# A change to a kernel

A Trainium2 kernel in Tile. Each change is traced through the code before it is run; then its result is given, and at the end why.

## The inputs

From the reference program:

~~~python
D_MODEL = 1024
BATCH = 1
SEQ = 512
DEPTH = 2
GRID_W = 64
CTX_LEN = 256
Q_BLOCK = 128
ROPE_THETA = 10000.0
EPS = 1e-6
N_MOD = 6
N_BRANCH = 3
CONV_DIM = 512
CONV_WIDTH = 31
MLA_HEADS = 8
MLA_Q_RANK = 384
MLA_KV_RANK = 256
MLA_NOPE = 64
MLA_ROPE = 32
MLA_V = 64
MLA_QK = MLA_NOPE + MLA_ROPE
GQA_HEADS = 8
GQA_KV_HEADS = 2
GQA_HEAD_DIM = 64
GQA_GROUP = GQA_HEADS // GQA_KV_HEADS
D_FF = 2816
FFN_CONV_WIDTH = 3
MLA_SCALE = MLA_QK ** -0.5
GQA_SCALE = GQA_HEAD_DIM ** -0.5
SECTION_WIDTHS = (2 * CONV_DIM, MLA_Q_RANK, MLA_KV_RANK, MLA_ROPE,
                  GQA_HEADS * GQA_HEAD_DIM, GQA_KV_HEADS * GQA_HEAD_DIM, GQA_KV_HEADS * GQA_HEAD_DIM,
                  N_BRANCH * D_MODEL)
IN_COLS = 2 * CONV_DIM + MLA_Q_RANK + MLA_KV_RANK + MLA_ROPE + (GQA_HEADS + 2 * GQA_KV_HEADS) * GQA_HEAD_DIM + N_BRANCH * D_MODEL
kernel_name = 'hybrid_conv_mla_gqa_dit_trunk'
~~~

The reference program's inputs, by name, type and shape:

~~~text
x: float32 [1, 512, 1024]
c: float32 [1, 1024]
ctx: float32 [1, 256, 1024]
c_ctx: float32 [1024]
w_mod: float32 [2, 1024, 6144]
b_mod: float32 [2, 6144]
g_norm1: float32 [2, 1024]
g_norm2: float32 [2, 1024]
w_in: float32 [2, 1024, 5536]
b_gate: float32 [2, 3072]
conv_dw_w: float32 [2, 31, 512]
conv_dw_b: float32 [2, 512]
conv_ln_g: float32 [2, 512]
conv_ln_b: float32 [2, 512]
w_conv_out: float32 [2, 512, 1024]
g_q_a: float32 [2, 384]
w_q_b: float32 [2, 384, 768]
g_kv_a: float32 [2, 256]
w_kv_b: float32 [2, 256, 1024]
g_mla_q: float32 [2, 96]
g_mla_k: float32 [2, 96]
w_mla_o: float32 [2, 512, 1024]
g_gqa_q: float32 [2, 64]
g_gqa_k: float32 [2, 64]
w_gqa_o: float32 [2, 512, 1024]
w_out: float32 [2, 1024, 1024]
w_up: float32 [2, 1024, 5632]
ffn_dw_w: float32 [2, 3, 5632]
ffn_dw_b: float32 [2, 5632]
w_down: float32 [2, 2816, 1024]
~~~

## The kernel

This version passes the check below. Parts that the changes do not touch are left out, as marked.

~~~python
from collections import deque
from contextlib import ExitStack
import concourse.bass as bass
import concourse.tile as tile
from concourse import mybir
from concourse._compat import with_exitstack
F32 = mybir.dt.float32
F32R = mybir.dt.float32r
I32 = mybir.dt.int32
AF = mybir.ActivationFunctionType
ALU = mybir.AluOpType
AX = mybir.AxisListType
L, D, NX, NCTX = 2, 1024, 512, 256
T = NX + NCTX
KD = D // 128
CW, CD = 31, 512
NH = 8
QK, NOPE, ROPE = 96, 64, 32
DFF = 2816
KF = DFF // 128
GROUPS = [6, 6, 5, 5]
# ... lines 22 to 28 stand in the diff
V_BMOD, V_GN1, V_GN2, V_BG = 0, 48, 56, 64
V_CW, V_CB, V_LG, V_LB = 88, 212, 216, 220
V_GQA, V_GKVA, V_FW, V_FB, V_N = 224, 227, 229, 361, 405
G_MQ, G_MK, G_GQ, G_GK = 0, 96, 192, 256
XS, CS = (0, NX, 0), (NX, NCTX, 1)
XA, XB = (0, NX // 2, 0), (NX // 2, NX // 2, 0)
class Step:
    def __init__(self, blocks, fn, budget):
        self.blocks, self.fn, self.budget = blocks, fn, budget
class Feeder:
    def __init__(self, blocks, load, split):
        self.blocks, self.load, self.split = blocks, load, split
        self.n_load = self.n_split = self.n_take = self.n_done = 0
        self.raw, self.ready = {}, {}
        self.hold = 0
    def feed(self):
        moved = True
        while moved:
            moved = False
            if self.n_load < len(self.blocks) and len(self.raw) < RAW_BUFS:
                self.raw[self.n_load] = self.load(self.blocks[self.n_load])
                self.n_load += 1
                moved = True
            if self.n_split < self.n_load:
                if not self.blocks[self.n_split][2]:
                    self.n_split += 1
                    moved = True
                elif self.hold is None and len(self.ready) < SPLIT_BUFS:
                    self.ready[self.n_split] = self.split(self.blocks[self.n_split], self.raw.pop(self.n_split))
                    self.n_split += 1
                    moved = True
    def take(self, n):
        self.feed()
        r = []
        for i in range(self.n_take, self.n_take + n):
            r.append(self.ready[i] if self.blocks[i][2] else self.raw[i])
        self.n_take += n
        return r
    def release(self):
        if self.n_done < self.n_take:
            i = self.n_done
            (self.ready if self.blocks[i][2] else self.raw).pop(i)
            self.n_done += 1
            self.feed()
@with_exitstack
def trunk_kernel(ctx: ExitStack, tc: tile.TileContext, x_t, ctx_t, cc, vec, grow, ident, rope,
                 w_mod, w_a, w_gq, w_kkv, w_gate, w_qb, w_kvb, w_br, w_o, w_up, w_dn, out):
    nc = tc.nc
    uid = [0]
    def nm(s):
        uid[0] += 1
        return f"{s}_{uid[0]}"
    const = ctx.enter_context(tc.tile_pool(name="const", bufs=1))
    rawp = ctx.enter_context(tc.tile_pool(name="rawp", bufs=RAW_BUFS))
    hip = ctx.enter_context(tc.tile_pool(name="hip", bufs=SPLIT_BUFS))
    lop = ctx.enter_context(tc.tile_pool(name="lop", bufs=SPLIT_BUFS))
    bigp = ctx.enter_context(tc.tile_pool(name="bigp", bufs=BIG_BUFS))
    pp = ctx.enter_context(tc.tile_pool(name="pp", bufs=HALF_BUFS))
    smp = ctx.enter_context(tc.tile_pool(name="smp", bufs=12))
    psp = ctx.enter_context(tc.tile_pool(name="psp", bufs=8, space=bass.MemoryType.PSUM))
    drp = ctx.enter_context(tc.tile_pool(name="drp", bufs=1, space=bass.MemoryType.DRAM))
    ctx.enter_context(tc.manual_schedule())
    def big(s, dt=F32):
        return bigp.tile([128, T], dt, tag="big", name=nm(s))
    def half(s, dt=F32):
        return pp.tile([128, 512], dt, tag="half", name=nm(s))
    def small(s):
        return smp.tile([128, 48], F32, tag="sm", name=nm(s))
    def psum(s):
        return psp.tile([128, 512], F32, tag="ps", name=nm(s))
    def dram(s, shape, dt=F32):
        return drp.tile(shape, dt, name=nm(s))
    mm = nc.tensor.matmul
    dma = nc.sync.dma_start
    act = nc.scalar.activation
    V, P = nc.vector, nc.gpsimd
    def cpA(o, i, scale=1.0):
        act(out=o, in_=i, func=AF.Copy, scale=scale)
    def cpV(o, i):
        V.tensor_copy(out=o, in_=i)
    def tt(e, o, a, b, op):
# ... lines 110 to 125 left out
    kr = const.tile([128, 6, ROPE], F32, name="kr")
# ... lines 127 to 134 left out
    def add(blocks, fn, budget=(0, 0)):
# ... lines 136 to 155 left out
    bgq, cvq = deque(), deque()
    def pump(bv, bp):
        while bgq and bv > 0:
            x = bgq.popleft()
            if x is None:
                break
            x[1]()
            bv -= x[0]
        while cvq and bp > 0:
            c, fn = cvq.popleft()
            fn()
            bp -= c
# ... lines 168 to 207 left out
    def bcast(o, r, t0, nt):
        for s0 in range(0, nt, 4):
            p = psum("bc")
            n = min(4, nt - s0)
            for t in range(n):
                mm(p[:, t * 128:(t + 1) * 128], lhsT=r[:, s0 + t:s0 + t + 1].to_broadcast([128, 128]),
# ... lines 214 to 229 left out
    class Norm:
# ... lines 231 to 243 left out
        def apply(self, ci, ks=range(KD)):
            l = self.l
            c0, n, s = self.chunks[ci]
            c = slice(c0, c0 + n)
# ... lines 248 to 296 left out
    def mod_tail(l, r, m):
# ... lines 298 to 300 left out
        tt(V, mods[l][:, r * 16:(r + 1) * 16, :].rearrange("p (j c) s -> p j c s", j=4),
           q.rearrange("p (c j x) -> p j c x", c=4, j=4)[:, :, :, 0:2],
           vm[l][:, V_BMOD + r * 16:V_BMOD + (r + 1) * 16].rearrange("p (j c) -> p j c", j=4)
           .unsqueeze(3).to_broadcast([128, 4, 4, 2]), ALU.add)
        if r in (0, 2):
# ... lines 306 to 308 left out
            stt(am[l][i][:], mods[l][:, o:o + 8, :], 1.0,
                vm[l][:, g:g + 8].unsqueeze(2).to_broadcast([128, 8, 2]), ALU.add, ALU.mult)
    def mod_step(l, r, kt, now=False):
        def fn(b):
            if kt == 0:
                mod_ps[0] = psum("mod")
            p = mod_ps[0]
            for j in range(4):
                mm(p[32 * j:32 * j + 32, :], lhsT=cs[:, kt, :], rhs=b[j // 2][:, (j % 2) * 512:(j % 2 + 1) * 512],
                   start=(kt == 0), stop=(kt == KD - 1), tile_position=(0, 32 * j))
            if kt == KD - 1:
                m = half("mrow")
                cpA(m[:], p[:])
                if now:
                    mod_tail(l, r, m)
                    feeder.hold = None
                else:
                    bgq.append(None)
                    bgq.append((0.5, lambda: mod_tail(l, r, m)))
# ... lines 328 to 363 left out
    def layer(l):
# ... lines 365 to 381 left out
        def late_loads(_):
            dma(gg[:], grow[l:l + 1, :].to_broadcast([128, 320]))
            tt(V, gg[:, G_MQ:G_MQ + NOPE], gg[:, G_MQ:G_MQ + NOPE], gg[:, G_MK:G_MK + NOPE], ALU.mult)
            st["rp"] = big("rp")
            dma(st["rp"][:], rope)
# ... lines 387 to 393 left out
        def glu_a(j, pa):
            sg, y, acc = st.pop("sg"), big("y"), big("acc")
            onpool = j in (1, 2)
            for p, s in pa:
                c = slice(s[0], s[0] + s[1])
# ... lines 399 to 402 left out
                def fn():
                    d = i - CW // 2
                    w = vcol(V_CW + j * CW + i)
                    tmp = big("ct") if onpool else None
                    for s in qseg:
                        a0, a1 = s[0] + max(0, -d), s[0] + s[1] - max(0, d)
                        if tmp is None:
                            stt(acc[:, a0:a1], y[:, a0 + d:a1 + d], w, acc[:, a0:a1], ALU.mult, ALU.add)
                        else:
                            cpA(tmp[:, a0:a1], y[:, a0 + d:a1 + d], w)
                            tt(P, acc[:, a0:a1], acc[:, a0:a1], tmp[:, a0:a1], ALU.add)
                return fn
            cost = nT / 768.0 * (1.9 if onpool else 1.06)
            (cvq if onpool else bgq).extend((cost, tap(i)) for i in range(CW) if i != CW // 2)
# ... lines 417 to 438 left out
        def latent(k, key, segs, gcol, blk):
            def fn(b):
                pz = [(psum("z"), s) for s in segs]
                gemm(pz, ktiles(b[0], 0, KD), st["H"])
                hi, lo = big("zh", F32R), big("zl", F32R)
                g = vcol(gcol + k)
                if k == 0:
                    st[key + "ss"] = SumSq()
                    st[key] = []
                for p, s in pz:
                    c = slice(s[0], s[0] + s[1])
                    act(out=hi[:, c], in_=p[:, 0:s[1]], func=AF.Copy, scale=g)
                    stt(lo[:, c], p[:, 0:s[1]], g, f(hi[:, c]), ALU.mult, ALU.subtract)
                st[key + "ss"].add([(p[:, 0:s[1]], s[0], s[1]) for p, s in pz])
                st[key].append((hi, lo))
# ... lines 454 to 459 left out
        def tok(wsrc, nb, kper, ncols, nt, evac, pre=None, tb=None):
            acc = {}
            for bi in range(nb):
                def fn(b, bi=bi):
                    H = st["H"]
                    hi, lo = b[0]
                    if bi == 0:
                        acc["p"] = [psum("tk") for _ in range(nt)]
                    if bi == 1 and pre:
                        pre()
                    kk = [k for k in range(bi * kper, min(KD, (bi + 1) * kper))]
                    for t in range(nt):
                        p, tc_ = acc["p"][t], slice(t * 128, (t + 1) * 128)
                        for i, k in enumerate(kk):
                            w = slice(i * ncols, (i + 1) * ncols)
                            hh, hl = H[k][0][:, tc_], H[k][1][:, tc_]
                            for q, (a, ww) in enumerate(((hh, hi[:, w]), (hh, lo[:, w]), (hl, hi[:, w]))):
                                mm(p[:, 0:ncols], lhsT=a, rhs=ww, start=(k == 0 and q == 0),
                                   stop=(k == KD - 1 and q == 2))
                        if bi == nb - 1:
                            evac(t, p)
# ... lines 481 to 496 left out
        def rope_kr():
            rp = st["rp"].rearrange("p (t c) -> p t c", c=192)
            q4, tmp = ROPE // 4, half("rt")
            tv = tmp[:, 0:4 * ROPE].rearrange("p (t a b e) -> p t a b e", t=4, a=2, b=2)
            v = kr[:, 0:4, :]
            v5 = v.rearrange("p t (a b e) -> p t a b e", a=2, b=2)
            s5 = rp[:, :, ROPE:2 * ROPE].rearrange("p t (a b e) -> p t a b e", a=2, b=2)
# ... lines 504 to 506 left out
            tt(P, v, v, rp[:, :, 0:ROPE], ALU.mult)
            tt(P, v, v, tmp[:, 0:4 * ROPE].rearrange("p (t e) -> p t e", t=4), ALU.add)
        def rope_tok(e, v, nh, dim, t, off):
# ... lines 510 to 517 left out
            for a in range(2):
                for bb in range(2):
                    tt(e, tv[:, :, a, bb, :], v5[:, :, a, 1 - bb, :],
                       s4[:, a, bb, :].unsqueeze(1).to_broadcast([128, nh, q4]), ALU.mult)
            tt(e, v, v, c.unsqueeze(1).to_broadcast([128, nh, dim]), ALU.mult)
# ... lines 523 to 546 left out
        def q_post():
# ... lines 548 to 550 left out
                def fn():
                    if t == 0:
                        ss[0] = small("qss")
                    head_ss(st["Q"][t].rearrange("p (h e) -> p h e", h=8), 8, QK, ss[0][:, t * 8:t * 8 + 8])
                return fn
            def b():
                r3 = small("rqb")
                cpV(r3[:, 0:n].rearrange("p (t h) -> p t h", h=8),
                    st["rqa"][:, 0:nq].unsqueeze(2).to_broadcast([128, nq, 8]))
# ... lines 560 to 565 left out
            def c(t):
                def fn():
                    qv = st["Q"][t].rearrange("p (h e) -> p h e", h=8)
                    for h in range(8):
                        stt(qv[:, h, :], qv[:, h, :], y[0][:, t * 8 + h:t * 8 + h + 1], gg[:, G_MQ:G_MQ + QK],
                            ALU.mult, ALU.mult)
                    if t < 4:
                        rope_tok(V, qv[:, :, NOPE:QK], 8, ROPE, t, 0)
                return fn
            bgq.extend((0.9, a(t)) for t in range(nq))
            bgq.append((3.4, b))
            bgq.extend((2.8, c(t)) for t in range(nq))
            g_post()
        def g_post():
            for (c0, nh, g0, ts_) in ((512, 2, G_GK, 6), (0, 8, G_GQ, nq)):
# ... lines 581 to 585 left out
                    def fn():
                        if t == 0:
                            ss[0] = small("gss")
                        head_ss(view(t), nh, 64, ss[0][:, t * nh:(t + 1) * nh])
# ... lines 590 to 594 left out
                def c(t, nh=nh, g0=g0, y=y, view=view):
                    def fn():
                        qv = view(t)
                        for h in range(nh):
                            stt(qv[:, h, :], qv[:, h, :], y[0][:, t * nh + h:t * nh + h + 1], gg[:, g0:g0 + 64],
                                ALU.mult, ALU.mult)
                        if t < 4:
                            rope_tok(V, qv, nh, 64, t, 64)
                    return fn
                bgq.extend((0.1 + 0.07 * nh, a(t)) for t in range(ts_))
                bgq.append((2.6, b))
                bgq.extend((0.38 * nh, c(t)) for t in range(ts_))
            def gv_split():
                vg = []
                for i in range(3):
                    a = big("vg", F32R)
                    for e in range(2):
# ... lines 612 to 616 left out
                        cpA(v3[:, :, 64:65], ones[:, 0:2].unsqueeze(2))
# ... lines 618 to 622 left out
        def ln_start(_):
# ... lines 624 to 636 left out
            def c(j):
                def fn():
                    for p, s in z["pm"]:
                        cc_ = slice(s[0], s[0] + s[1])
                        stt(acc[j][:, cc_], p[:, 0:s[1]], -1.0 / CD, acc[j][:, cc_], ALU.mult, ALU.add)
                    z["ss"].add([(acc[j][:, s[0]:s[0] + s[1]], s[0], s[1]) for s in qseg])
                return fn
# ... lines 644 to 649 left out
                def fn():
                    a_, sg = acc[j], [half("lsg") for _ in qseg]
                    hi, lo = big("ch", F32R), big("cl", F32R)
                    stt(a_[:, :nT], a_[:, :nT], vcol(V_LG + j), z["rb"][:, :nT], ALU.mult, ALU.mult)
                    for (c0, n, i), t in zip(qseg, sg):
                        act(out=t[:, 0:n], in_=a_[:, c0:c0 + n], func=AF.Sigmoid, bias=vcol(V_LB + j))
                        stt(a_[:, c0:c0 + n], a_[:, c0:c0 + n], vcol(V_LB + j), t[:, 0:n], ALU.add, ALU.mult)
                    cpA(hi[:, :nT], a_[:, :nT])
                    tt(P, lo[:, :nT], a_[:, :nT], f(hi[:, :nT]), ALU.subtract)
                    z["o", j] = hi, lo
                return fn
            def spill(j):
                def fn():
                    for i, t in enumerate(z.pop(("o", j))):
                        dma(cv_d[l][j][i][:, :nT], f(t[:, :nT]))
                return fn
            bgq.append((2.6, a))
            bgq.extend((None, None))
            bgq.append((0.1, b))
            bgq.extend((2.1, c(j)) for j in range(4))
            bgq.extend((None, None))
            bgq.append((2.6, d))
            bgq.extend((None, None))
            bgq.append((0.1, e))
            for j in range(4):
                if j > 1:
                    bgq.append((0, spill(j - 2)))
                bgq.append((2.0, g(j)))
            bgq.extend([None, (0, spill(2)), None, (0, spill(3))])
# ... lines 679 to 682 left out
        def gate(i):
            br, m = i % 3, i // 3
            def fn(b):
                gate_spill()
                pz = [(psum("gt"), s) for s in qseg]
                gemm(pz, ktiles(b[0], 0, KD), st["H"])
                for p, s in pz:
                    o = half("go")
                    act(out=o[:, 0:s[1]], in_=p[:, 0:s[1]], func=AF.Sigmoid, bias=vcol(V_BG + br * KD + m))
                    st["gs"].append((gate_d[l][m][br][:, s[0]:s[0] + s[1]], o[:, 0:s[1]]))
                if not (bgq or cvq or st.get("ln")):
                    st["ln"] = True
                    ln_start(None)
            add([W(w_gate[l, br * KD + m], 1024)], fn, bud)
        for i in range(24):
            gate(i)
            if i < 22:
                bg_step()
        def attn_pre(_):
            st.pop("H"), st.pop("ln")
            gate_spill()
        add([], attn_pre)
        def kvproj(b):
            A = Attention()
            st["A"] = A
            A.prologue(0)
            st.pop("gv")()
            kva, r = st.pop("kva"), st["rkva"]
            K = [big("km") for _ in range(6)]
            VT = []
            for t in range(6):
                pk, pv = psum("pk"), psum("pv")
                for p, c0 in ((pk, 0), (pv, 512)):
                    for k in range(2):
                        hh, hl = kva[k][0][:, t * 128:(t + 1) * 128], kva[k][1][:, t * 128:(t + 1) * 128]
                        hi, lo = b[k]
                        for q, (a, w) in enumerate(((hh, hi), (hh, lo), (hl, hi))):
                            mm(p[:], lhsT=a, rhs=w[:, c0:c0 + 512], start=(k == 0 and q == 0),
                               stop=(k == 1 and q == 2))
                cpA(K[t].rearrange("p (h e) -> p h e", h=8)[:, :, 0:NOPE], pk.rearrange("p (h e) -> p h e", h=8))
                if t % 2 == 0:
                    vc_ = big("vc", F32R)
                va = big("va", F32R)
                v3 = va[:, 0:520].rearrange("p (h e) -> p h e", e=65)
                p3 = pv.rearrange("p (h e) -> p h e", e=64)
                act(out=v3[:, :, 0:64], in_=p3, func=AF.Copy, scale=r[:, t:t + 1])
                cpA(v3[:, :, 64:65], ones[:, 0:8].unsqueeze(2))
                stt(va[:, 520:712].rearrange("p (h e) -> p h e", e=64), p3[:, 0:3, :], r[:, t:t + 1],
                    f(v3[:, 0:3, 0:64]), ALU.mult, ALU.subtract)
                o = 320 * (t % 2)
                stt(vc_[:, o:o + 320].rearrange("p (h e) -> p h e", e=64), p3[:, 3:8, :], r[:, t:t + 1],
                    f(v3[:, 3:8, 0:64]), ALU.mult, ALU.subtract)
                VT.append((va, vc_, o))
                A.prologue(t + 1)
            st["K"], st["VT"] = K, VT
            k_post()
        add([W(w_kvb[l, k], 1024) for k in range(2)], kvproj)
        def k_post():
            K, r = st["K"], st["rkva"]
            z = {}
            def a(t):
                def fn():
                    if t == 0:
                        z["ss"] = small("kss")
                    head_ss(K[t].rearrange("p (h e) -> p h e", h=8)[:, :, 0:NOPE], 8, NOPE,
                            z["ss"][:, t * 8:t * 8 + 8])
                return fn
            def b():
                sr, sq = small("krs"), half("krq")
                z["sr"] = sr
                sv = sq[:, 0:192].rearrange("p (t e) -> p t e", t=6)
                act(out=sv, in_=kr[:], func=AF.Square)
                V.tensor_reduce(out=sr[:, 0:6], in_=sv, axis=AX.X, op=ALU.add)
                tt(P, kr[:], kr[:], gg[:, G_MK + NOPE:G_MK + QK].unsqueeze(1).to_broadcast([128, 6, ROPE]), ALU.mult)
                rope_kr()
                st.pop("rp")
            def b1():
                r3, s3, v = small("rkb"), small("skb"), small("kv")
                z["r3"], z["v"], sr = r3, v, z["sr"]
                cpV(r3[:].rearrange("p (t h) -> p t h", h=8), r[:, 0:6].unsqueeze(2).to_broadcast([128, 6, 8]))
                cpV(s3[:].rearrange("p (t h) -> p t h", h=8), sr[:, 0:6].unsqueeze(2).to_broadcast([128, 6, 8]))
                tt(V, v[:], z["ss"][:], r3[:], ALU.mult)
                tt(V, v[:], v[:], r3[:], ALU.mult)
                tt(V, v[:], v[:], s3[:], ALU.add)
                V.tensor_scalar(v[:], v[:], 1.0 / QK, EPS, op0=ALU.mult, op1=ALU.add)
            def b2():
                z["yr"] = small("kyr")
                tt(V, z["yr"][:], z["y"][:], z["r3"][:], ALU.mult)
            def c(t):
                def fn():
                    kv = K[t].rearrange("p (h e) -> p h e", h=8)
                    tt(P, kv[:, :, 0:NOPE], kv[:, :, 0:NOPE],
                       z["yr"][:, t * 8:t * 8 + 8].unsqueeze(2).to_broadcast([128, 8, NOPE]), ALU.mult)
                    tt(P, kv[:, :, NOPE:QK], kr[:, t, :].unsqueeze(1).to_broadcast([128, 8, ROPE]),
                       z["y"][:, t * 8:t * 8 + 8].unsqueeze(2).to_broadcast([128, 8, ROPE]), ALU.mult)
                return fn
            bgq.extend((0.6, a(t)) for t in range(6))
            bgq.extend([(0.6, b), (0.8, b1)] + rsqrt_parts(z, 48) + [(0.2, b2)])
            bgq.extend((0.4, c(t)) for t in range(6))
        def transp(dst, src, t0, n, rows):
            p = psum("tp")
            for i in range(n):
                nc.tensor.transpose(p[0:rows, i * 128:(i + 1) * 128], src(t0 + i), idn[:])
            dst(p, slice(t0 * 128, (t0 + n) * 128), n * 128)
        class Head:
            def max_rows(self, t):
                w, k = self.maxq(t)
                if t in (0, 4):
                    self.m2 = small("mx2")
                for i, (c0, n) in enumerate(((0, 512), (512, 256)) if t < 4 else ((512, 256),)):
                    p = psum("mx")
                    mm(p[:, 0:n], lhsT=w, rhs=k[:, c0:c0 + n], start=True, stop=True)
                    o = 2 * (t % 4) + i
                    V.tensor_reduce(out=self.m2[:, o:o + 1], in_=p[:, 0:n], axis=AX.X, op=ALU.max)
                if t == 3:
                    self.mcat(True)
                if t == 5:
                    self.mcat(False)
            def mcat(self, x):
                mx = mxs[0 if x else 1]
                n = 4 if x else 2
                mv = mx.rearrange("p (a b) -> p a b", b=32)[:, 0:n, 0]
                m3 = self.m2[:, 0:2 * n].rearrange("p (a b) -> p a b", b=2)
                if x:
                    tt(V, mv, m3[:, :, 0], m3[:, :, 1], ALU.max)
                else:
                    cpV(mv, m3[:, :, 0])
            def fin(self, x):
                mx = mxs[0 if x else 1]
                p = psum("mt")
                nc.tensor.transpose(p[:, 0:128], mx[:], idn[:])
                for i in range(4 if x else 2):
                    c0 = (0 if x else 512) + i * 128
                    cpA(self.mrow(slice(c0, c0 + 128)), p[32 * i:32 * i + 1, 0:128], -1.0)
        class GHead(Head):
            scale = GQA_SCALE
            def __init__(self, h):
                self.idx = self.h = h
                self.kv = h // 4
            def trans_a(self):
                h, kv = self.h, self.kv
                if h % 4 == 0:
                    kk, kl = big("kk", F32R), big("kl", F32R)
                    def ksrc(t):
                        return st["gt"][t][:, 512 + 64 * kv:576 + 64 * kv]
                    def kdst(p, c, n):
                        cpA(kk[0:64, c], p[0:64, 0:n])
                        tt(V, kl[0:64, c], p[0:64, 0:n], f(kk[0:64, c]), ALU.subtract)
                        cpV(kk[64:128, c], f(kk[0:64, c]))
                    transp(kdst, ksrc, 0, 4, 64)
                    transp(kdst, ksrc, 4, 2, 64)
                    dma(f(kl[64:65, :]), ones_d)
                    st["gk"] = kk, kl
                self.kk, self.kl = st["gk"]
            def trans_b(self):
                h = self.h
                qs, q2 = big("qs", F32R), big("q2", F32R)
                self.qs, self.q2 = qs, q2
                def src(t):
                    return st["gt"][t][:, 64 * h:64 * h + 64]
                def dst(p, c, n):
                    cpA(qs[0:64, c], p[0:64, 0:n])
                    tt(V, qs[64:128, c], p[0:64, 0:n], f(qs[0:64, c]), ALU.subtract)
                    cpV(q2[0:64, c], f(qs[0:64, c]))
                transp(dst, src, 0, 4, 64)
                if not last:
                    transp(dst, src, 4, 2, 64)
            def maxq(self, t):
                return self.qs[:, t * 128:(t + 1) * 128], self.kk
            def mrow(self, c):
                return self.q2[64:65, c]
            def passes(self, kc, qc):
                return ((self.kk[:, kc], self.qs[:, qc]), (self.kl[0:65, kc], self.q2[0:65, qc]))
            def v(self, t):
                a, o = st["vg"][t]
                kv = self.kv
                return a[:, o + 65 * kv:o + 65 * kv + 65], a[:, o + 130 + 64 * kv:o + 194 + 64 * kv]
        class MHead(Head):
            scale = MLA_SCALE
            def __init__(self, h):
                self.idx, self.h = h + 8, h
            def mk(self, srct, hi, lo, nt):
# ... lines 865 to 872 left out
            def trans_a(self):
                self.kh, self.kl = big("kh", F32R), big("kl", F32R)
                dma(f(self.kh[96:97, :]), ones_d)
                self.mk(st["K"], self.kh, self.kl, 6)
# ... lines 877 to 891 left out
        class Attention:
# ... lines 893 to 912 left out
            def score(self, hd, u):
                t, x = u
                p = psum("st")
                if x:
                    ops = hd.passes(slice(t * 128, t * 128 + 128), slice(0, 512))
                    for i, (a, b) in enumerate(ops):
                        mm(p[:], lhsT=a, rhs=b, start=(i == 0), stop=(i == len(ops) - 1))
                else:
                    for e in range(2):
                        ops = hd.passes(slice((4 + e) * 128, (5 + e) * 128), slice(512, 768))
# ... lines 923 to 935 left out
            def pv(self, hd, u, pr):
# ... lines 937 to 950 left out
                else:
                    o = psum("oc")
                    for e in range(2):
                        vh, vl = hd.v(4 + e)
                        c = slice(e * 256, (e + 1) * 256)
# ... lines 956 to 966 left out
            def norm2(self, h):
# ... lines 968 to 971 left out
                dma(self.rb[h][0:64, :nT], sd[1:2, :nT].to_broadcast([64, nT]))
# ... lines 973 to 980 left out
            def quick_b(self, h):
                o, u, r = 64 * (h % 2), self.U.pop(h), self.rc.pop(h)
                if h % 2 == 0:
                    self.pr[h // 2] = u
                pr = self.pr[h // 2]
                for c0, n, _ in qseg:
                    p = psum("nb")
                    for t in range(n // 128):
                        w = c0 // 128 + t
                        mm(p[0:64, t * 128:(t + 1) * 128], lhsT=r[:, w:w + 1].to_broadcast([128, 64]), rhs=idn[:],
                           start=True, stop=True)
                    tt(V, pr[o:o + 64, c0:c0 + n], u[0:64, c0:c0 + n], p[0:64, 0:n], ALU.mult)
            def norm3(self, h):
                o, u = 64 * (h % 2), self.U.pop(h)
                if h % 2 == 0:
                    self.pr[h // 2] = u
                tt(V, self.pr[h // 2][o:o + 64, :nT], u[0:64, :nT], self.rb.pop(h)[0:64, :nT], ALU.mult)
            def norm4(self, h):
                if h % 2 == 0:
                    return
                j, pr = h // 2, self.pr.pop(h // 2)
                hi, lo = big("oh", F32R), big("ol", F32R)
                cpV(hi[:, :nT], pr[:, :nT])
                tt(V, lo[:, :nT], pr[:, :nT], f(hi[:, :nT]), ALU.subtract)
                if h < 8:
                    dma(og_d[l][j][0][:, :nT], f(hi[:, :nT]))
                    dma(og_d[l][j][1][:, :nT], f(lo[:, :nT]))
                else:
                    st["om"].append((hi, lo))
            def reload(self, n):
                q = st.setdefault("rl", [(k, d, j, i) for k, d in (("cvo", cv_d), ("ogo", og_d)) for j in range(4)
                                         for i in range(2)])
                for _ in range(min(n, len(q))):
                    k, d, j, i = q.pop(0)
                    t = big("rel", F32R)
                    dma(f(t[:, :nT]), d[l][j][i][:, :nT])
                    lst = st.setdefault(k, [])
                    if i == 0:
                        lst.append([t])
                    else:
                        lst[-1].append(t)
            def run(self, _):
                nu = len(self.units)
                seq = [(h, i) for h in range(16) for i in range(nu)]
                prs = {}
                for g in range(len(seq) + LAG):
                    h, i = seq[g] if g < len(seq) else (16, g - len(seq))
                    hd = self.heads[h] if h < 16 else None
                    nx = self.heads[h + 1] if h + 1 < 16 else None
                    if nx and i == nu - 1:
                        nx.fin(True)
                    if hd:
                        prs[g] = self.score(hd, self.units[i])
                    if g >= LAG:
                        ph, pi = seq[g - LAG]
                        self.pv(self.heads[ph], self.units[pi], prs.pop(g - LAG))
                    n2 = self.heads[h + 2] if h + 2 < 16 else None
                    if nx:
                        if i < 4:
                            nx.max_rows(i)
                    if n2 and i == nu - 3:
                        n2.trans_a()
                    if n2 and i == nu - 2:
                        n2.trans_b()
                    if hd and not last:
                        if i == 0:
                            hd.max_rows(4)
                        if i == 1:
                            hd.max_rows(5)
                        if i == 3:
                            hd.fin(False)
                    if hd:
                        self.low(self.units[i], prs[g])
                    if 2 <= h < 16:
                        if last and i == 0:
                            self.norm2(h - 2)
                        if i == (3 if last else 2) and not (last and h == 15):
                            self.norm3(h - 2)
                        if i == (4 if last else 3) and not (last and h == 15):
                            self.norm4(h - 2)
                    if last and h == 16 and i == 0:
                        self.norm3(13)
                    if last and h == 16 and i == 2:
                        self.norm4(13)
                    if not last and 1 <= h < 15 and i == nu - 1:
                        self.norm2(h - 1)
                    if h < 6 and i in (1, 3, 5):
                        pump(0.5, 0)
                    if h == 6 and i == 0:
                        while bgq:
                            pump(1e9, 0)
                    if h == 8 and i == LAG:
                        for k in ("gt", "vg", "gk"):
                            st.pop(k)
                    if h == 13 and i == nu - 1:
                        st.pop("Q"), st.pop("K")
                    if (h == 13 and i == nu - 1) or h in (14, 15):
                        self.reload(1 if h == 15 or 1 < i < nu - 1 else 2)
                    if h == 15 and i == nu - 2:
                        self.quick_a(14)
                    if h == 15 and i == nu - 1:
                        self.quick_b(14)
                    if h == 16 and i == 1:
                        gates_a(0)
                        gates_b(0)
                st.pop("VT"), st.pop("rl")
                self.heads = None
        add([], lambda b: st["A"].run(b))
        def gates_a(m):
            r = {}
            for br in (0, 2):
                r[br, 0] = half("gx")
                dma(r[br, 0][:], gate_d[l][m][br][:, 0:512])
            if not last:
                t = half("gc")
                for i, br in enumerate((0, 2)):
                    r[br, 1] = t[:, i * 256:(i + 1) * 256]
                    dma(r[br, 1], gate_d[l][m][br][:, 512:768])
            st["ga", m] = r
        def gates_b(m):
            r = {(1, 0): half("gx")}
            dma(r[1, 0][:], gate_d[l][m][1][:, 0:512])
            if not last:
                r[1, 1] = half("gc")
                dma(r[1, 1][:, 0:256], gate_d[l][m][1][:, 512:768])
            st["gb", m] = r
        def merge_a(m):
            def fn(b):
                if m == 0:
                    st["mg"] = []
                if m + 1 < KD:
                    gates_a(m + 1)
                if m > 0:
                    gates_b(m)
                g = st.pop(("ga", m))
                tot = big("mt")
                for i, (br, acts) in enumerate(((0, st["cvo"]), (2, st["ogo"]))):
                    pss = [(psum("bx"), s) for s in qseg]
                    gemm(pss, ktiles(b[0], 4 * i, 4), acts)
                    if (m, i) == (0, 0):
                        st["A"].quick_a(15)
                    tmp = tot if i == 0 else big("mu")
                    for p, s in pss:
                        c = slice(s[0], s[0] + s[1])
                        tt(V, tmp[:, c], p[:, 0:s[1]], g[br, s[2]][:, 0:s[1]], ALU.mult)
                tt(P, tot[:, :nT], tmp[:, :nT], tot[:, :nT], ALU.add)
                st["tot", m] = tot
                if m == KD - 1:
                    st.pop("cvo"), st.pop("ogo")
            add([W(w_br[l, m, :, 0:1024], 1024)], fn)
        def merge_b(m):
            def fn(b):
                g = st.pop(("gb", m))
                tot, tmp = st.pop(("tot", m)), big("mu")
                pss = [(psum("bx"), s) for s in qseg]
                gemm(pss, ktiles(b[0], 0, 4), st["om"])
                hi, lo = big("mh", F32R), big("ml", F32R)
                for p, s in pss:
                    c = slice(s[0], s[0] + s[1])
                    tt(V, tmp[:, c], p[:, 0:s[1]], g[1, s[2]][:, 0:s[1]], ALU.mult)
                    tt(V, tot[:, c], tmp[:, c], tot[:, c], ALU.add)
                    cpA(hi[:, c], tot[:, c])
                    tt(V if m == 7 else P, lo[:, c], tot[:, c], f(hi[:, c]), ALU.subtract)
                st["mg"].append((hi, lo))
                if m >= KD - 2:
                    X = st.setdefault("X", [])
                    for k in range(4 * (m - KD + 2), 4 * (m - KD + 3)):
                        t = big("x")
                        if l == 0:
                            dma(t[:, 0:NX], x_t[k * 128:(k + 1) * 128, :])
                            dma(t[:, NX:T], ctx_t[k * 128:(k + 1) * 128, :])
                        else:
                            dma(t[:, :nT], x_d[k][:, :nT])
                        X.append(t)
                if m == 0:
                    warm(AF.Silu)
                if m == KD - 1:
                    st.pop("om")
                    st["nn"] = Norm(l, 1, st["X"], n2seg)
# ... lines 1160 to 1171 left out
        def update(m, pss, gcol):
            for p, s in pss:
                c = slice(s[0], s[0] + s[1])
# ... lines 1175 to 1178 left out
                def fn(b):
                    acts = st[key][:nk]
                    pz = [[(psum("pz"), s) for s in qseg] for _ in range(2)]
                    ws = [ktiles(b[i], 0, nk) for i in range(2)]
                    for i in range(2):
                        gemm(pz[i], ws[i], acts, range(nk - 1))
                    for i in range(2):
                        gemm(pz[i], ws[i], acts, [nk - 1])
                        feeder.release()
                        update(m + i, pz[i], gcol)
                        if norm:
                            st[norm].square(m + i, [0, 1])
                        after(m + i)
                    if m + 2 == KD:
                        on_end()
                add([W(wsrc(m + i), nk * 128) for i in range(2)], fn)
            def quad(m):
                def fn(b):
                    acts = st[key][:nk]
                    ws = [ktiles(b[i], 0, nk) for i in range(4)]
                    N = st[norm]
                    for ci, s in enumerate(segs):
                        for i in range(4):
                            pz = [(psum("pz"), s)]
                            gemm(pz, ws[i], acts)
                            update(m + i, pz, gcol)
                            N.square(m + i, [ci])
                            if ci == 1:
                                after(m + i)
                                if i == 0:
                                    N.sums(0)
                                if i == 1:
                                    N.spread(0)
                                    N.apply(0, range(2))
                                if i == 2:
                                    N.apply(0, range(2, 4))
                                if i == 3:
                                    N.apply(0, range(4, KD))
                                feeder.release()
                    on_end()
# ... lines 1219 to 1230 left out
        def ffn_half(j, i, pz):
            acc = big("fc")
            o = V_FW + 3 * (j + i * KF)
            for p, s in pz:
                c = slice(s[0], s[0] + s[1])
# ... lines 1236 to 1256 left out
                def fn(b):
                    n2 = st["nn"]
                    tiles, full = [], []
                    for i in range(4):
                        if last:
                            p = psum("up")
                            tiles.append([(p[:, s[0]:s[0] + s[1]], s) for s in n2seg])
                            full.append([(p, XS)])
                        else:
                            full.append([(psum("up"), s) for s in qseg])
                            tiles.append(full[-1])
                    def done(i):
                        (ffn_a if i % 2 else ffn_g)(i // 2, full[i])
                    first_quad(b, n2, tiles, done)
                    st["H2"] = n2.H
                    st.pop("nn")
# ... lines 1273 to 1275 left out
                    def fn(b):
                        pz = [(psum("up"), s) for s in qseg]
                        gemm(pz, ktiles(b[0], 0, KD), st["H2"])
                        (ffn_a if i else ffn_g)(j, pz)
# ... lines 1280 to 1321 left out
    for s in steps:
        b = feeder.take(len(s.blocks))
        pump(*s.budget)
# ... lines 1325 to 1327 left out
def _prep(i):
# ... lines 1329 to 1335 left out
    o = np.cumsum([0, 2 * CD, 384, 256, ROPE, 512, 128, 128, 3 * D])
# ... lines 1337 to 1352 left out
    for dim in (ROPE, NOPE):
# ... lines 1354 to 1361 left out
    a["rope"] = np.concatenate(tabs, axis=1).astype(np.float32).reshape(4, 128, 192).transpose(1, 0, 2).reshape(128, 768)
# ... lines 1363 to 1379 left out
_ORDER = ["x_t", "ctx_t", "cc", "vec", "grow", "ident", "rope", "w_mod", "w_a", "w_gq", "w_kkv", "w_gate",
# ... lines 1381 to 1400 left out
~~~

## The check

Each version is built for the chip and then run in the instruction-level simulator with its race detector on. The run must end, and the outputs must be finite and agree with the reference within bounds. A version can fail by a data race, a semaphore race, a deadlock, NaN or inf, wrong values, a read of memory that it has not written, or a refusal by the build. The simulator fills memory that was never written with NaN and refuses most reads of bytes that still belong to an earlier tile. Tile gives a tile its slot at its first write; tiles of one tag take their slots in the order in which the code first writes them, while other ready work may be reordered; a deadlock over slots is found when the kernel is built.

## Change 1, to the kernel above

~~~diff
--- before.py
+++ after.py
@@ -22,7 +22,7 @@
 EPS = 1e-6
 MLA_SCALE = QK ** -0.5
 GQA_SCALE = NOPE ** -0.5
-RAW_BUFS, SPLIT_BUFS, BIG_BUFS, HALF_BUFS = 4, 4, 41, 12
+RAW_BUFS, SPLIT_BUFS, BIG_BUFS, HALF_BUFS = 4, 4, 40, 14
 LAG = 5
 POOL_LO = (2, 5)
 DVE_HI, DVE_LO = (0,), (5,)
~~~

### Trace

1. The diff has one hunk, the constants line. `BIG_BUFS` goes from 41 to 40 and `HALF_BUFS` from 12 to 14. This touches pool `bigp` (tag "big", [128, 768] 4-byte, 3072 B per partition) and pool `pp` (tag "half", [128, 512], 2048 B). No shape, index, semaphore or PSUM bank is edited.

2. Space. `bigp` goes from 125952 to 122880 B and `pp` from 24576 to 28672 B, so growth is 1024 B. The weight pools, taking 1024 fp32 columns, are 12 × 4096 = 49152 B. `smp` is 12 × 192 = 2304 B. These sum to 203008 B. The Trainium skill gives about 208 KiB usable, leaving about 9,800 B for `const`. Visible constants include two `vm` of 256 B, `gg` 1280, `kr` 768, `idn` 512, two `mxs` of 512, `mods`, `am` and `cs`. Part of `const` is left out, so no exact total can be formed. A refusal is possible but not shown.

3. Halves. Two more slots only loosen the "half" tag; no index depends on the count. This closes.

4. Does any point need 41 live big tiles? The candidate is layer 0 attention, with nT = 768. Held throughout the early GQA heads:
   - `st["Q"]`, 6 (768 columns each; allocation left out, only `big` fits).
   - `K = [big("km") for _ in range(6)]`, 6.
   - `st["gt"]`, 6, until head 7's `trans_b`.
   - `va`, 6, and `vc_`, 3.
   - `vg`, 3.

   The total is 30. Each group of four heads adds `kk, kl`, and each head adds `qs, q2`.

5. First trips. There are seven units (six x, one context), so `nu` = 7. At h = 1, i = 6 the count is 30, one `gk` pair, `qs/q2` for heads 1's successors (4), `U(0)`, `rb(0)` and perhaps `rp`, giving 39. It fits in 40.

6. h = 2. At i = 4, `n2.trans_a()` is head 4, so `h % 4 == 0` makes new `kk, kl` while heads 2 and 3 still read the old pair. Live: 30 + 4 + 4 (`qs/q2` of 2 and 3) + `U(1)` + `pr[0]` (head 0's U, kept by `norm3`) = 40. At i = 5, `trans_b` asks for two more, 42 in program order. Is that already a deadlock? `cpA(qs...)` waits on ScalarE, but TensorE can go on to the score of (2, 6), whose operands exist and which needs only a PSUM slot. That releases head 2's pair. The question closes for both 41 and 40.

7. h = 2, i = 6. After that score: 30 + 4 `gk` + 4 (`qs/q2` of heads 3 and 4) + `U(1)` + `pr[0]` = 40. Then `self.norm2(h - 1)` writes `self.rb[1]` by `dma(self.rb[h][0:64, :nT], ...)`, the 41st tile. With 41 slots it fits exactly; with 40 it waits.

8. Which release can serve it?
   - `U(1)` and `rb(1)` are last used in `norm3(1)` at h = 3, i = 2, which reads `rb(1)` itself.
   - `pr[0]` ends in `norm4(1)`, after that.
   - Old `kk, kl` and head 3's `qs, q2` end only with the score at (3, 6).

   So can TensorE run ahead to (3, 6)?

9. VectorE stops at `tt(V, self.pr[h // 2][o:o + 64, :nT], u..., self.rb.pop(h)...)` in h = 3, i = 2. The kernel's `tc.manual_schedule()` keeps VectorE in its written order, so later VectorE work stays behind it. That includes `nx.max_rows(3)` of head 4 at i = 3, with its reduces and `self.mcat(True)`, which writes `mxs[0]`.

10. At (3, 6) the code runs `nx.fin(True)` first: `nc.tensor.transpose(p[:, 0:128], mx[:], idn[:])` reads `mxs[0]` and so waits for that `mcat`. `prs[g] = self.score(...)` follows it. `tc.manual_schedule()` keeps TensorE in its written order too, so the last score of head 3 cannot pass the transpose. The cycle is: `rb(1)` slot → score (3, 6) → `fin(True)` transpose → `mcat(True)` → `norm3(1)` → `rb(1)`. `U(2)`, written after `rb(1)` in the same tag, waits as well and gives nothing back.

11. Does step 6's run-ahead escape apply at another place? At h = 3, i = 3, `norm4(1)` asks for `oh, ol`, reaching 42. There `mcat(True)` is already ahead of it on VectorE, so TensorE can reach score (3, 6). That explains how 41 slots survive, and marks the `rb(1)` point as the strict one.

12. Later heads: `gt` leaves after h = 5, so pressure falls. The merge and FFN counts rest partly on omitted lines and are not settled here.

13. Weighing. The cycle of step 10 holds on every schedule, provided the unseen allocations of Q, `gt`, `U` and `rb` are big tiles; their widths say so. The space refusal is only possible. The forecast is a slot deadlock found at build, with first wait at `rb(1)`.

Verdict before the run: it deadlocks (chance of passing: 13 in 100).

### Result

The version deadlocked.

~~~text
DeadlockException: Deadlock detected!
Tile rb_973_5222 (needed by I-5223, InstDMACopy from kernel.py::972) is waiting for a slot of tag 'big' of pool 'bigp' (bufs=40); all of that tag's slots are held by gt_357_1744, gt_358_1745, gt_359_1746, gt_360_1747, gt_361_1748, gt_362_1749, kk_746_4462, kk_951_5146, kl_747_4463, kl_952_5147, km_757_4516, km_758_4517, km_759_4518, km_760_4519, km_761_4520, km_762_4521, q2_900_4975, q2_962_5178, qm_406_2118, qm_407_2119, qm_408_2120, qm_409_2121, qm_410_2122, qm_411_2123, qs_899_4974, qs_961_5177, u_844_4803, u_897_4969, va_766_4538, va_769_4558, va_786_4621, va_789_4641, va_793_4662, va_797_ [cut]
If the tiles on a line above must be live at the same time, raise bufs= for their tag or give some of them another tag.
  line 1396, in kernel: with _tile.TileContext(nc) as tc:
~~~

## Trying a fix

Steps 7 to 10 found this. I-5223 is the DMA of `norm2(1)`; `rb_973` is the 41st tile for `bufs=40`. The holders include both `kk`/`kl` pairs, `qs_899`/`q2_900`, `qs_961`/`q2_962` and two `u` tiles. Finishing head 1 before `trans_a` of head 4 removes `rb` and both `u`.

~~~diff
--- before.py
+++ after.py
@@ -1039,4 +1039,8 @@
                         if i < 4:
                             nx.max_rows(i)
+                    if not last and 1 <= h < 15 and i == nu - 3:
+                        self.norm2(h - 1)
+                        self.norm3(h - 1)
+                        self.norm4(h - 1)
                     if n2 and i == nu - 3:
                         n2.trans_a()
@@ -1052,5 +1056,5 @@
                     if hd:
                         self.low(self.units[i], prs[g])
-                    if 2 <= h < 16:
+                    if last and 2 <= h < 16:
                         if last and i == 0:
                             self.norm2(h - 2)
@@ -1063,6 +1067,4 @@
                     if last and h == 16 and i == 2:
                         self.norm4(13)
-                    if not last and 1 <= h < 15 and i == nu - 1:
-                        self.norm2(h - 1)
                     if h < 6 and i in (1, 3, 5):
                         pump(0.5, 0)
~~~

With `LAG` 5 and seven units, the last `pv` of head h - 1 precedes the new calls. At (2, 4) they peak at 39 tiles; after them 36 remain, and head 4 brings four more: 40. At (3, 3) the count is lower than before. Space is unchanged. The new order rests on `pv` writing `U` at once, as `quick_a` suggests. The main risk is a later phase, in left-out lines, that also needed 41 tiles. Chance of passing: 70 in 100.

The patched version deadlocked.

~~~text
DeadlockException: Deadlock detected!
Tile ct_2672_14682 (needed by I-14683, InstActivation from kernel.py::106) is waiting for a slot of tag 'big' of pool 'bigp' (bufs=40); all of that tag's slots are held by acc_2555_13961, acc_2558_13967, acc_2576_14063, acc_2591_14153, gt_2663_14623, gt_2664_14624, gt_2665_14625, gt_2666_14626, gt_2667_14627, gt_2668_14628, hh_2492_13676, hh_2494_13678, hh_2496_13680, hh_2498_13682, hh_2500_13684, hh_2502_13686, hh_2504_13688, hh_2506_13690, hl_2493_13677, hl_2495_13679, hl_2497_13681, hl_2499_13683, hl_2501_13685, hl_2503_13687, hl_2505_13689, hl_2507_13691, rp_2595_14164, y_2557_13966, y_257 [cut]
Tile raw_2680_14720 (needed by I-14721, InstDMACopy from kernel.py::146) is waiting for a slot of tag 'raw' of pool 'rawp' (bufs=4); all of that tag's slots are held by raw_2642_14454, raw_2654_14534, raw_2660_14608, raw_2671_14675.
[cut]
~~~

### A second try, on top of the first

The run shows the first fault gone: no attention `rb` or `u` appears. A second one that it hid now shows. `ct_2672` is the `tmp` of a Pool tap, written by `cpA` (line 106). The printed holders are 4 `acc`, 6 `gt`, 16 `hh`/`hl`, one `rp` and two `y`, 29 in all; the message is cut there, and the other 11 are likely a `y` and the ten `zh`/`zl`. So `ct` is a 41st tile, again set off by `bufs=40`. The numbers lie far above the first attention's, likely layer 1, where `nT` is 512. There a tap needs only 512 columns, so `half`, which the change enlarged, can hold it. The `raw_2680` line names another tag; its releases likely queue behind the `ct`. Layer 0 needs 768 columns and keeps `big`.

~~~diff
--- before.py
+++ after.py
@@ -404,5 +404,5 @@
                     d = i - CW // 2
                     w = vcol(V_CW + j * CW + i)
-                    tmp = big("ct") if onpool else None
+                    tmp = (half if last else big)("ct") if onpool else None
                     for s in qseg:
                         a0, a1 = s[0] + max(0, -d), s[0] + s[1] - max(0, d)
~~~

The last layer's `ct` no longer asks for a big slot, so the 40 printed and cut holders fit. A `ct` lives only from its `cpA` to one Pool add, and the half tag has 14 slots where 12 served before. Space and indices stay within bounds, since the last layer's taps end at column 512. The risk is a later big request of layer 1 that also needed the 41st slot; most of those phases are no wider than layer 0's, which got through. Chance of passing: 72 in 100.

The patched version passed the check.

The pass confirms that both waits are gone at 40 and 14 slots; the patched version was not run on a chip. It cures the fault: three live tiles leave the first peak, and `ct` leaves the tag. The space given to `norm2(h - 1)` before `norm3(h - 1)` is given up. Layer 1, the cut holders and `qseg` were guesses. The `ct` hunk ran only with the first.

## Why change 1 failed

The message shows a first write that waits for a slot of its tag. Such a wait ends only if some release of a slot does not depend on that write. The written order of VectorE and TensorE, which the kernel's `tc.manual_schedule()` keeps, made every release that could have served `rb(1)` depend on it. `BIG_BUFS` of 41 had left exactly one slot here.

The second fault follows the same rule: a short-lived tap buffer also needs a slot at its first write, and all 40 were held. Why none of those holders could be released is not shown: it rests on left-out lines and on the cut part of the message.

On a chip. The build stops while the instructions are being ordered, so no program exists and nothing reaches a chip.

The trace in hindsight. The forecast was right, and by the right cause. Step 7 decided it with its count of 40, and steps 8 to 10 closed the cycle.

One phrase is false. Step 13's "first wait at `rb(1)`": by step 6's own count, 40 tiles are live before head 4's `qs` and `q2`, so those wait earlier and are served by head 2's last score. `rb[1]` is the first wait that nothing serves.

The seven units and the allocations of Q, `gt`, `U` and `rb` rested on left-out lines; the message settles the allocations, which all appear in 'big'. Step 2's space doubt is closed too: the patched version keeps every pool at the changed size and was built.

Step 12 named only the merge and FFN counts as not settled. The second shortage, of a `ct` tile, lies in the last layer's convolution taps, which the trace did not count.

To carry over. When a pool loses a slot, count the tiles of that tag live at each first write around every peak, short-lived buffers included. Where the count exceeds the slots, follow the release through each engine's written order, where `tc.manual_schedule()` pins it as here, to see whether it depends on the waiting tile. A build that stops at one deadlock says nothing of later peaks.
